# Column order of the streamed adaLN weights for groups B and C: weight loads, bias load and the store to the scratch tile

A Trainium2 kernel in Tile, reviewed for correctness before it was run.

## The reference

~~~python
import jax, jax.numpy as jnp
from jax import lax
import numpy as np
D_MODEL = 1024
BATCH = 1
SEQ = 128
DEPTH = 1
DEC_BATCH = 1
DEC_SEQ = 1024
PAST_LEN = 128
GRID_W = 64
GLA_HEADS = 4
GLA_DK = D_MODEL // 16
GLA_DV = D_MODEL // 8
GLA_LOWRANK = 16
GLA_GATE_NORM = 16.0
HGRN_HEADS = 4
HGRN_EXPAND = D_MODEL // 8
HGRN_DV = D_MODEL // 8
GLA_KW = GLA_HEADS * GLA_DK
GLA_VW = GLA_HEADS * GLA_DV
HGRN_KW = HGRN_HEADS * HGRN_EXPAND
HGRN_VW = HGRN_HEADS * HGRN_DV
IN_SIZES = (GLA_KW, GLA_KW, GLA_VW, GLA_VW, 2 * GLA_LOWRANK, HGRN_KW, 2 * HGRN_KW, HGRN_VW, HGRN_VW)
IN_WIDTH = GLA_KW * 2 + GLA_VW * 2 + 2 * GLA_LOWRANK + HGRN_KW * 3 + HGRN_VW * 2
FFN_HIDDEN = ((8 * D_MODEL // 3 + 127) // 128) * 128
CONV_W = 3
CHUNK = 16
EPS = 1e-6
kernel_name = 'hybrid_gla_hgrn2_diffusion_step'
def rmsnorm(x, g):
    xf = x.astype(jnp.float32)
    y = xf * lax.rsqrt(jnp.mean(xf * xf, axis=-1, keepdims=True) + EPS)
    return (y * g.astype(jnp.float32)).astype(x.dtype)
def chunk_gated_linear(q, k, v, log_f, s0):
    B, H, T, DK = q.shape
    DV = v.shape[-1]
    N = T // CHUNK
    f32 = jnp.float32
    q = q.astype(f32).reshape(B, H, N, CHUNK, DK)
    k = k.astype(f32).reshape(B, H, N, CHUNK, DK)
    v = v.astype(f32).reshape(B, H, N, CHUNK, DV)
    b = jnp.cumsum(log_f.astype(f32).reshape(B, H, N, CHUNK, DK), axis=3)
    b_last = b[:, :, :, -1:, :]
    lower = jnp.tril(jnp.ones((CHUNK, CHUNK), dtype=bool))[:, :, None]
    rel = b[:, :, :, :, None, :] - b[:, :, :, None, :, :]
    decay = jnp.exp(jnp.where(lower, rel, -jnp.inf))
    scores = jnp.einsum('bhnid,bhnijd,bhnjd->bhnij', q, decay, k)
    o_intra = jnp.einsum('bhnij,bhnjv->bhniv', scores, v)
    q_in = q * jnp.exp(b)
    k_out = k * jnp.exp(b_last - b)
    f_chunk = jnp.exp(b_last[:, :, :, 0, :])
    def step(S, xs):
        qc, kc, vc, fc = xs
        o = jnp.einsum('bhcd,bhdv->bhcv', qc, S)
        S = fc[..., None] * S + jnp.einsum('bhcd,bhcv->bhdv', kc, vc)
        return S, o
    xs = (jnp.moveaxis(q_in, 2, 0), jnp.moveaxis(k_out, 2, 0), jnp.moveaxis(v, 2, 0), jnp.moveaxis(f_chunk, 2, 0))
    s_final, o_inter = lax.scan(step, s0.astype(f32), xs)
    o = o_intra + jnp.moveaxis(o_inter, 0, 2)
    return o.reshape(B, H, T, DV), s_final
def bidir_scan(q, k_fwd, k_bwd, v, logf_fwd, logf_bwd, s0_fwd, s0_bwd):
    flip = lambda t: jnp.flip(t, axis=2)
    o_f, s_f = chunk_gated_linear(q, k_fwd, v, logf_fwd, s0_fwd)
    o_b, s_b = chunk_gated_linear(flip(q), flip(k_bwd), flip(v), flip(logf_bwd), s0_bwd)
    return o_f + flip(o_b), s_f, s_b
def to_heads(t, n):
    B, T, W = t.shape
    return t.reshape(B, T, n, W // n).transpose(0, 2, 1, 3)
def hybrid_mixer(h, s_gla, s_hgrn, w_in, w_gla_up, b_gla, lb, gla_norm, hgrn_norm, w_out):
    B, T, _ = h.shape
    offsets = np.cumsum(IN_SIZES)[:-1].tolist()
    q_a, k_a, v_a, g_a, lr_a, q_b, f_b, i_b, g_b = jnp.split(h @ w_in, offsets, axis=-1)
    lr = lr_a.reshape(B, T, 2, GLA_LOWRANK)
    alpha_logit = jnp.einsum('btdr,drk->dbtk', lr, w_gla_up) + b_gla[:, None, None, :]
    log_alpha = jax.nn.log_sigmoid(alpha_logit.astype(jnp.float32)) / GLA_GATE_NORM
    qa = to_heads(q_a, GLA_HEADS) * (GLA_DK ** -0.5)
    ka = to_heads(k_a, GLA_HEADS)
    va = to_heads(v_a, GLA_HEADS)
    o_a, sa_f, sa_b = bidir_scan(qa, ka, ka, va, to_heads(log_alpha[0], GLA_HEADS), to_heads(log_alpha[1], GLA_HEADS), s_gla[:, 0], s_gla[:, 1])
    o_a = rmsnorm(o_a.transpose(0, 2, 1, 3).astype(h.dtype), gla_norm) * jax.nn.silu(g_a).reshape(B, T, GLA_HEADS, GLA_DV)
    f_raw = f_b.reshape(B, T, 2, HGRN_KW).astype(jnp.float32)
    log_f = jnp.logaddexp(jnp.log(lb), jnp.log1p(-lb) + jax.nn.log_sigmoid(f_raw))
    i_gate = -jnp.expm1(log_f)
    qb = to_heads(q_b, HGRN_HEADS)
    vb = to_heads(i_b, HGRN_HEADS)
    o_h, sb_f, sb_b = bidir_scan(qb, to_heads(i_gate[:, :, 0], HGRN_HEADS), to_heads(i_gate[:, :, 1], HGRN_HEADS), vb, to_heads(log_f[:, :, 0], HGRN_HEADS), to_heads(log_f[:, :, 1], HGRN_HEADS), s_hgrn[:, 0], s_hgrn[:, 1])
    o_h = rmsnorm(o_h.transpose(0, 2, 1, 3).astype(h.dtype), hgrn_norm) * jax.nn.silu(g_b).reshape(B, T, HGRN_HEADS, HGRN_DV)
    merged = jnp.concatenate([o_a.reshape(B, T, GLA_VW), o_h.reshape(B, T, HGRN_VW)], axis=-1)
    new_gla = jnp.stack([sa_f, sa_b], axis=1).astype(s_gla.dtype)
    new_hgrn = jnp.stack([sb_f, sb_b], axis=1).astype(s_hgrn.dtype)
    return merged @ w_out, new_gla, new_hgrn
def dw_conv(u, conv_w, conv_b, grid):
    B, T, C = u.shape
    if grid:
        rows = T // GRID_W
        img = u.reshape(B, rows, GRID_W, C)
        out = lax.conv_general_dilated(img, conv_w[:, :, None, :], (1, 1), 'SAME', dimension_numbers=('NHWC', 'HWIO', 'NHWC'), feature_group_count=C)
        out = out.reshape(B, T, C)
    else:
        out = lax.conv_general_dilated(u, conv_w[CONV_W // 2][:, None, :], (1,), 'SAME', dimension_numbers=('NWC', 'WIO', 'NWC'), feature_group_count=C)
    return out + conv_b
def conv_ffn(h, w_up, conv_w, conv_b, w_down, grid):
    u = dw_conv(h @ w_up, conv_w, conv_b, grid)
    gate, up = jnp.split(u, 2, axis=-1)
    return (jax.nn.silu(gate) * up) @ w_down
def trunk_layer(x, mod, s_gla, s_hgrn, norm1, norm2, w_in, w_gla_up, b_gla, lb, gla_norm, hgrn_norm, w_out, w_ffn_up, ffn_conv, b_ffn_conv, w_ffn_down, grid):
    shift1, scale1, gate1, shift2, scale2, gate2 = jnp.split(mod, 6, axis=-1)
    h = rmsnorm(x, norm1) * (1 + scale1) + shift1
    mix, new_gla, new_hgrn = hybrid_mixer(h, s_gla, s_hgrn, w_in, w_gla_up, b_gla, lb, gla_norm, hgrn_norm, w_out)
    x = x + gate1 * mix
    h = rmsnorm(x, norm2) * (1 + scale2) + shift2
    x = x + gate2 * conv_ffn(h, w_ffn_up, ffn_conv, b_ffn_conv, w_ffn_down, grid)
    return x, new_gla, new_hgrn
def setup_inputs(seed: int = 0) -> dict:
    key = jax.random.key(seed)
    ks = jax.random.split(key, 24)
    n = lambda i, shape: jax.random.normal(ks[i], shape, jnp.float32)
    return {
        'x_prompt': n(0, (BATCH, SEQ, D_MODEL)),
        'x_sample': n(1, (DEC_BATCH, DEC_SEQ, D_MODEL)),
        'state_gla': 0.5 * n(2, (DEC_BATCH, DEPTH, 2, GLA_HEADS, GLA_DK, GLA_DV)),
        'state_hgrn': 0.5 * n(3, (DEC_BATCH, DEPTH, 2, HGRN_HEADS, HGRN_EXPAND, HGRN_DV)),
        'c': n(4, (DEC_BATCH, D_MODEL)),
        'c_ctx': n(5, (D_MODEL,)),
        'w_ada': 0.5 * D_MODEL ** -0.5 * n(6, (DEPTH, D_MODEL, 6 * D_MODEL)),
        'b_ada': 0.02 * n(7, (DEPTH, 6 * D_MODEL)),
        'norm1': 1.0 + 0.02 * n(8, (DEPTH, D_MODEL)),
        'norm2': 1.0 + 0.02 * n(9, (DEPTH, D_MODEL)),
        'w_in': D_MODEL ** -0.5 * n(10, (DEPTH, D_MODEL, IN_WIDTH)),
        'w_gla_up': GLA_LOWRANK ** -0.5 * n(11, (DEPTH, 2, GLA_LOWRANK, GLA_KW)),
        'b_gla': 0.1 * n(12, (DEPTH, 2, GLA_KW)),
        'hgrn_lb': 0.5 * n(13, (DEPTH + 1, 2, HGRN_KW)),
        'gla_norm': 1.0 + 0.02 * n(14, (DEPTH, GLA_DV)),
        'hgrn_norm': 1.0 + 0.02 * n(15, (DEPTH, HGRN_DV)),
        'w_out': D_MODEL ** -0.5 * n(16, (DEPTH, D_MODEL, D_MODEL)),
        'w_ffn_up': D_MODEL ** -0.5 * n(17, (DEPTH, D_MODEL, 2 * FFN_HIDDEN)),
        'ffn_conv': (CONV_W * CONV_W) ** -0.5 * n(18, (DEPTH, CONV_W, CONV_W, 2 * FFN_HIDDEN)),
        'b_ffn_conv': 0.02 * n(19, (DEPTH, 2 * FFN_HIDDEN)),
        'w_ffn_down': FFN_HIDDEN ** -0.5 * n(20, (DEPTH, FFN_HIDDEN, D_MODEL)),
        'final_norm': 1.0 + 0.02 * n(21, (D_MODEL,)),
    }
def reference(x_prompt, x_sample, state_gla, state_hgrn, c, c_ctx, w_ada, b_ada, norm1, norm2, w_in, w_gla_up, b_gla, hgrn_lb, gla_norm, hgrn_norm, w_out, w_ffn_up, ffn_conv, b_ffn_conv, w_ffn_down, final_norm):
    lb_all = jnp.cumsum(jax.nn.softmax(hgrn_lb.astype(jnp.float32), axis=0), axis=0)
    bp = x_prompt.shape[0]
    zero_gla = jnp.zeros((bp, 2, GLA_HEADS, GLA_DK, GLA_DV), state_gla.dtype)
    zero_hgrn = jnp.zeros((bp, 2, HGRN_HEADS, HGRN_EXPAND, HGRN_DV), state_hgrn.dtype)
    xp, xs = x_prompt, x_sample
    gla_states, hgrn_states = [], []
    for l in range(DEPTH):
        mod_ctx = (jax.nn.silu(c_ctx) @ w_ada[l] + b_ada[l])[None, None, :]
        mod_lat = (jax.nn.silu(c) @ w_ada[l] + b_ada[l])[:, None, :]
        layer_w = (norm1[l], norm2[l], w_in[l], w_gla_up[l], b_gla[l], lb_all[l], gla_norm[l], hgrn_norm[l], w_out[l], w_ffn_up[l], ffn_conv[l], b_ffn_conv[l], w_ffn_down[l])
        xp, sg, sh = trunk_layer(xp, mod_ctx, zero_gla, zero_hgrn, *layer_w, grid=False)
        gla_states.append(sg)
        hgrn_states.append(sh)
        xs, _, _ = trunk_layer(xs, mod_lat, state_gla[:, l], state_hgrn[:, l], *layer_w, grid=True)
    y_prompt = rmsnorm(xp, final_norm)
    y_sample = rmsnorm(xs, final_norm)
    new_state_gla = jnp.stack(gla_states, axis=1)
    new_state_hgrn = jnp.stack(hgrn_states, axis=1)
    return (y_prompt, y_sample, new_state_gla, new_state_hgrn)
_drawn_inputs = setup_inputs
def setup_inputs(seed=0):
    import zlib
    import numpy as np
    out = dict(_drawn_inputs(seed))
    spreads = {}
    factors = {'state_gla': 8.0,
     'state_hgrn': 7.513,
     'norm2': 8.0,
     'gla_norm': 8.0,
     'hgrn_norm': 8.0,
     'b_ffn_conv': 8.0,
     'final_norm': 2.749}
    for name, (base, spread) in spreads.items():
        noise = np.random.default_rng([zlib.crc32(name.encode()), seed]).standard_normal(out[name].shape)
        drawn = base * np.exp(spread * noise) if base else spread * noise
        out[name] = __import__('jax').numpy.asarray(drawn.astype(out[name].dtype))
    for name, factor in factors.items():
        out[name] = (out[name] * factor).astype(out[name].dtype)
    return out
~~~

## The kernel before

This version passed the check below.

Parts that the change does not touch are left out, as marked.

~~~python
from contextlib import ExitStack, nullcontext
from itertools import chain
import concourse.bass as bass
import concourse.tile as tile
from concourse import mybir
from concourse._compat import with_exitstack
F32 = mybir.dt.float32
F32R = mybir.dt.float32r
BF16 = mybir.dt.bfloat16
U8 = mybir.dt.uint8
AF = mybir.ActivationFunctionType
ALU = mybir.AluOpType
PSUM = bass.MemoryType.PSUM
DRAM = bass.MemoryType.DRAM
P = 128
D = 1024
NS = 1024
NT = 1152
NTILE = 9
KT = 8
BL = 384
NHID = 22
NPAIR = 11
HID = 2816
GRID = 64
BURST_AHEAD = 1000
NLOW = 5
LB = 32
NROW = 16
EPS = 1e-6
def aps(t, off, dims, p0=0, p1=P):
    b = t[p0:p1, off : off + 1]
    return bass.AP(b.tensor, b.offset, [list(b.ap[0])] + [list(d) for d in dims])
def flat(t):
    n = len(t.shape)
# ... lines 36 to 40 left out
def kernel_body(ctx: ExitStack, tc: tile.TileContext, ins, outs, stop=None):
    nc = tc.nc
    y_prompt, y_sample, new_gla, new_hgrn = outs
    def pool(stack, name, bufs, space=None, side=None):
# ... lines 45 to 47 left out
        return stack.enter_context(tc.tile_pool(name=name, bufs=bufs, reuse_waits="tile", **kw))
    mm = nc.tensor.matmul
    anchor = {}
    def after(key):
# ... lines 52 to 60 left out
    masks = mixc.tile([P, 7, P], U8, name="masks")
    low_masks = mixc.tile([P, NLOW, LB], U8, name="low_masks")
    ident = const.tile([P, P], F32, name="ident")
    mhalf = const.tile([P, 1], F32, name="mhalf")
    nc.gpsimd.memset(mhalf, -0.5)
    one_c = const.tile([P, 1], F32, name="one_c")
    nc.gpsimd.memset(one_c, 1.0)
    scr_merged = [[dram.tile([P, 2, 2, BL], F32, name=f"scr_m{p}_{b}") for b in range(3)] for p in range(4)]
    scr_wo = [dram.tile([P, 2, D], F32, name=f"scr_wo{f}") for f in range(8)]
    scr_x1 = [dram.tile([P, D], F32, name=f"scr_x1_{t}") for t in range(NTILE)]
    scr_pre = [dram.tile([P, D], F32, name=f"scr_pre_{t}") for t in range(6)]
    scr_lr = [dram.tile([P, BL], F32, name=f"scr_lr{b}") for b in range(3)]
    scr_mod = {g: dram.tile([P, 512], F32, name=f"scr_mod{g}") for g in "BC"}
    scr_g = [dram.tile([P, NT], F32, name=f"scr_g{c}") for c in range(NHID)]
    scr_s = [dram.tile([P, 4, 512], F32, name=f"scr_s{j}") for j in range(NPAIR)]
    scr_up = [dram.tile([P, 8, 512], F32, name=f"scr_up{x}") for x in "hl"]
    scr_t = [dram.tile([NPAIR, P, 512], F32, name=f"scr_t{i}") for i in range(4)]
# ... lines 78 to 86 left out
    def load_w(srcs, shape, eng, high=nc.scalar):
# ... lines 88 to 91 left out
        else:
            wp = turn("w")
            raw = turn("raw").tile([P] + shape, F32, name="raw", tag="raw")
            hi = wp["h"].tile([P] + shape, F32R, name="wh", tag="wh")
            lo = wp["l"].tile([P] + shape, F32R, name="wl", tag="wl")
# ... lines 97 to 113 left out
    def reload_w_out(f):
        slots["n"] += 1
        wp = turn("w")
        hi = wp["h"].tile([P, D], F32R, name="wh", tag="wh")
        lo = wp["l"].tile([P, D], F32R, name="wl", tag="wl")
# ... lines 119 to 138 left out
    w_down = ins["w_ffn_down"][0]
    w_ada = ins["w_ada"][0]
    seq = []
    def seq_cols(c):
# ... lines 143 to 186 left out
    PRODUCTS = {
# ... lines 188 to 230 left out
            if k >= pos["issued"]:
                pos["got"].append(seq[k][1]())
                pos["issued"] = k + 1
            k += 1
    def next_w():
        prefetch_w()
        while pos["used"] in stored:
            pos["used"] += 1
            prefetch_w()
        pos["used"] += 1
        return pos["got"][pos["used"] - 1]
    def next_ws(n):
        prefetch_w()
        pos["used"] += n
        return pos["got"][pos["used"] - n : pos["used"]]
    es_ps1 = ExitStack()
    ps_lv = pool(es_ps1, "ps_lv", 2, PSUM)
    ps_x = pool(es_ps1, "ps_x", 1, PSUM)
    ps_a = pool(es_ps1, "ps_a", 1, PSUM)
    ps_o = pool(es_ps1, "ps_o", 2, PSUM)
    ps_mm = pool(es_ps1, "ps_mm", 2, PSUM)
    es_h = ExitStack()
    hp = pool(es_h, "h1", 48, side="right")
    es1 = ExitStack()
    pjp = pool(es1, "pj", 13)
    es0 = ExitStack()
    rowp = pool(es0, "rows", 1)
    wap_ = pool(es0, "wa", 12)
    xp = pool(es0, "x", 3)
    tp = pool(es0, "t", 7)
    crow = rowp.tile([16, P], F32, name="crow")
    nc.sync.dma_start(crow[0:8, :], ins["c_ctx"].rearrange("(k p) -> k p", p=P))
    nc.sync.dma_start(crow[8:16, :], ins["c"].rearrange("o (k p) -> (o k) p", p=P))
    nc.sync.dma_start(ident, ins["ident"])
    modr = {}
    def load_bias(gi, g):
        nc.vector.memset(modr[g], 0.0)
        t = modr[g][:, :]
        pitch = list(t.ap[0])[0]
        for v in range(2):
            dst = bass.AP(t.tensor, t.offset + v * pitch, [[32 * pitch, 4], [1, 512]])
            nc.scalar.dma_start(dst, ins["b_ada"][0, gi * 2048 : (gi + 1) * 2048].rearrange("(j n) -> j n", j=4))
    csil = rowp.tile([16, P], F32, name="csil")
    nc.scalar.activation(csil, crow, AF.Sigmoid)
    nc.vector.tensor_tensor(csil, csil, crow, op=ALU.mult)
    cT = mixc.tile([P, KT, 32], F32, name="cT")
    nc.vector.memset(cT, 0.0)
    pt = ps_x.tile([P, 512], F32, name="x", tag="x")
    nc.tensor.transpose(pt[:, 0:16], csil, ident[0:16, 0:16])
    nc.vector.tensor_copy(cT[:, :, 0:2], pt[:, 0:16].rearrange("p (v k) -> p k v", v=2))
    def ada_mm(ps, piece, kt, js):
        for i, j in enumerate(js):
            mm(
                ps[32 * j : 32 * j + 32, :],
                cT[:, kt, :],
                piece[:, i * 512 : (i + 1) * 512],
                start=(kt == 0),
                stop=(kt == KT - 1),
                skip_group_check=True,
            )
    modc = {}
    def ada_finish(g, ps):
        nc.vector.tensor_tensor(modr[g], ps, modr[g], op=ALU.add)
    def ada_cols(g, js, dst):
        if g == "A":
            pt = ps_x.tile([P, 4, P], F32, name="x", tag="x")
        else:
            pt = ps_a.tile([P, 512], F32, name="ada", tag="ada").rearrange("p (q n) -> p q n", q=4)
        for q in range(4):
            nc.tensor.transpose(pt[:, q, :], modr[g][:, q * P : (q + 1) * P], ident)
        for jj, j in enumerate(js):
            nc.vector.tensor_copy(dst[:, 4 * jj : 4 * jj + 4, :], pt[:, :, 32 * j : 32 * j + 2])
    vrow = rowp.tile([P, P], F32, name="vrow")
    nc.vector.memset(vrow, 0.0)
    r = 0
    col = {}
    for nm, ap, n in (
        ("norm1", ins["norm1"].rearrange("o (k p) -> (o k) p", p=P), 8),
        ("norm2", ins["norm2"].rearrange("o (k p) -> (o k) p", p=P), 8),
        ("b_gla", ins["b_gla"].rearrange("o d (k p) -> (o d k) p", p=P), 4),
        ("lb", ins["hgrn_lb"].rearrange("l d (k p) -> (l d k) p", p=P), 16),
        ("gla_norm", ins["gla_norm"], 1),
# ... lines 313 to 318 left out
    vcol = const.tile([P, P], F32, name="vcol")
    x_in = {}
    def load_x(t):
        x_in[t] = (xp if t > 5 else wap_).tile([P, D], F32, name="xt", tag="xt" if t > 5 else "wa")
        nc.sync.dma_start(x_in[t], x_src(t))
    def rstd_of(sq_pool, x, tag, junk=None):
        if junk is None:
            junk = sq_pool.tile([P, D], BF16, name="junk", tag="junk" + tag, bufs=1)
        st = sq_pool.tile([P, 2], F32, name="st", tag="st" + tag, bufs=4)
# ... lines 328 to 334 left out
    modA = [rowp.tile([2 * 32, 512], F32, name=f"modA{i}") for i in range(2)]
    for i in range(2):
        nc.vector.memset(modA[i], 0.0)
        t = modA[i][:, :]
        pitch = list(t.ap[0])[0]
        for v in range(2):
            dst = bass.AP(t.tensor, t.offset + v * pitch, [[32 * pitch, 2], [1, 512]])
            nc.scalar.dma_start(
                dst, ins["b_ada"][0, 0:2048].rearrange("(j h n) -> h j n", j=2, h=2)[i]
            )
    psA = []
    for i in range(2):
        ps = (ps_a, ps_mm)[i].tile([2 * 32, 512], F32, name="ada", tag=("ada", "mm")[i])
        psA.append(ps)
        for kt in range(KT):
            wa = wap_.tile([P, 2, 512], F32, name="wa", tag="wa")
            nc.sync.dma_start(
                wa, w_ada[kt * P : (kt + 1) * P, 0:2048].rearrange("p (j h n) -> p h j n", j=2, h=2)[:, i]
            )
            for j in range(2):
# ... lines 355 to 368 left out
    wlr = rowp.tile([P, KT, 32], F32, name="wlr")
# ... lines 370 to 375 left out
    pt = ps_x.tile([P, 512], F32, name="x", tag="x")
    nc.tensor.transpose(pt[:, 0:P], vrow, ident)
    nc.vector.tensor_copy(vcol, pt[:, 0:P])
    s1 = [mixc.tile([P, 4, 2], F32, name=f"s1_{i}") for i in range(2)]
    b1 = [mixc.tile([P, 4, 2], F32, name=f"b1_{i}") for i in range(2)]
    def ada_first(i):
        nc.vector.tensor_tensor(modA[i], psA[i], modA[i], op=ALU.add)
        pt = ps_x.tile([P, 4, P], F32, name="x", tag="x")
        for q in range(4):
            nc.tensor.transpose(pt[:, q, 0:64], modA[i][:, q * P : (q + 1) * P], ident[0:64, 0:64])
        nc.vector.tensor_copy(b1[i], pt[:, :, 0:2])
        for v in range(2):
# ... lines 388 to 396 left out
    lbt = mixc.tile([P, 4, 8], F32, name="lbt")
# ... lines 398 to 405 left out
    lb_c = mixc.tile([P, 8], F32, name="lb_c")
    om_c = mixc.tile([P, 8], F32, name="om_c")
    nc.vector.tensor_tensor(lb_c, lbt[:, 1, :], lbt[:, 3, :], op=ALU.mult)
    nc.vector.tensor_tensor(om_c, lbt[:, 2, :], lbt[:, 3, :], op=ALU.mult)
    def modulate(g, xns, s, b, hi, lo, psum, tpool, lo_eng, each=None, t_act=(), kts=range(KT)):
        for kt in kts:
            pool_, tag = psum[kt % len(psum)]
            pt = pool_.tile([P, BL], F32, name="x", tag=tag)
            for i in range(3):
                nc.tensor.transpose(pt[:, i * P : (i + 1) * P], xns[i][:, kt * P : (kt + 1) * P], ident)
            t = tpool.tile([P, BL], F32, name="tt", tag="tt")
            parts = [(0, BL, 1)] if g < 2 else [(0, 2 * P, 1), (2 * P, BL, 0)]
# ... lines 418 to 432 left out
    h1h = [[hp.tile([P, BL], F32R, name=f"h1h{k}", tag="h") for _ in range(3)] for k in range(KT)]
    h1l = [[hp.tile([P, BL], F32R, name=f"h1l{k}", tag="h") for _ in range(3)] for k in range(KT)]
    def proj_d(w, b):
        hi, lo = w
        ps = ps_mm.tile([P, BL], F32, name="mm", tag="mm")
# ... lines 438 to 443 left out
    def new_pj(nm):
        return pjp.tile([P, BL], F32, name=nm, tag="pj")
# ... lines 446 to 450 left out
    for g in (2, 1, 0):
# ... lines 452 to 455 left out
        plr = ps_mm.tile([P, BL], F32, name="mm", tag="mm")
# ... lines 457 to 491 left out
        lrs = tp.tile([P, BL], F32, name="lrs", tag="lrs", bufs=1)
# ... lines 493 to 505 left out
    mraw = wap_.tile([P, 7, P], F32, name="mraw", tag="wa")
# ... lines 507 to 511 left out
    s2 = const.tile([P, KT, 2], F32, name="s2")
    b2 = const.tile([P, KT, 2], F32, name="b2")
# ... lines 514 to 524 left out
    BN = [slice(b * BL, (b + 1) * BL) for b in range(3)]
    ORDER = (2, 1, 0)
    T_ORDER = (6, 7, 8, 3, 4, 5, 0, 1, 2)
    def proj_d_steps(w, b, done):
        hi, lo = w
        ps = ps_mm.tile([P, BL], F32, name="mm", tag="mm")
# ... lines 531 to 538 left out
    def proj_t_steps(w, t, done):
        ps = ps_mm.tile([P, 2 * P], F32, name="mm", tag="mm")
# ... lines 541 to 558 left out
    def v_steps(into):
        w = next_w()
        vs = [vp.tile([P, NTILE, P], F32, name="v", tag="v") for _ in range(2)]
# ... lines 562 to 579 left out
    D_COLS, V_COLS = 9 * KT * BL, 3 * NTILE * KT * 2 * P
# ... lines 581 to 595 left out
    F_ORDER = (0, 1, 3, 5, 4, 2, 6)
    FIRST = [(half, f) for f in F_ORDER[:5] for half in range(2)] + [(half, f) for half in range(2) for f in F_ORDER[5:]]
    LAST = [(half, f) for p in ((2, 3), (4, 5)) for half in range(2) for f in p]
    LAST += [(half, f) for half in range(2) for f in (0, 1, 6)]
    IN_ORDER = [(half, f) for half in range(2) for f in range(7)]
    placed = []
    BEHIND = {
# ... lines 603 to 610 left out
    def fill_steps():
        early = []
        for f in range(2):
            early.append(qp.tile([P, 2, BL], F32R, name="me", tag="Q"))
# ... lines 615 to 617 left out
        mh7 = late.tile([P, 3, 2, BL], F32R, name="mh7", tag="mh7")
        conv_c.append(late.tile([P, 396], F32, name="convc"))
        gate1[1] = late.tile([P, D], F32, name="gate1_1", tag="gate")
# ... lines 621 to 625 left out
        for g in "BC":
            modr[g] = rawp.tile([P, 512], F32, name="modr", tag="raw")
            nc.sync.dma_start(modr[g], scr_mod[g])
        def load_merged(b, p):
            if p < 3:
                t = mht.tile([P, 2, 2, BL], F32R, name="mh", tag="mh")
                nc.sync.dma_start(t.bitcast(F32), scr_merged[p][b])
            else:
                t = mhs.tile([P, 1, 2, BL], F32R, name="mh6", tag="mh6")
# ... lines 635 to 642 left out
        wos = {f: wop.tile([P, 2, D], F32R, name="wo", tag=f"wo{f}") for f in (3, 5, 4, 6)}
# ... lines 644 to 657 left out
        for j in range(2):
            rr = 32 * j + 1
            nc.sync.dma_start(gate[:, j * 512 : (j + 1) * 512], scr_mod["B"][rr : rr + 1, :].to_broadcast([P, 512]))
        for b in range(2):
            if b == 1:
                ms = [load_merged(b, p) for p in range(4)]
            for i in range(3):
                t = 3 * b + i
                xs = flat(vp.tile([P, NTILE, P], F32, name="v", tag="v"))
# ... lines 667 to 671 left out
                for half, f in order:
                    cs = slice(half * 512, (half + 1) * 512)
                    if f == first:
                        pss[half] = ps_mm.tile([P, 512], F32, name="mm", tag="mm")
# ... lines 676 to 680 left out
                    if f == 6:
                        e = evp.tile([P, 512], F32, name="ev", tag="ev")
# ... lines 683 to 686 left out
                if t == 0:
                    cv = ins["ffn_conv"].rearrange("o a b (k p) -> (o a b k) p", p=P)
                    cr = flat(vp.tile([P, NTILE, P], F32, name="v", tag="v"))
# ... lines 690 to 692 left out
                if t == 2:
                    pt = ps_a.tile([P, 512], F32, name="ada", tag="ada").rearrange("p (j n) -> p j n", j=4)
                    for j in range(4):
                        nc.tensor.transpose(pt[:, j, 0:99], cr[0:99, j * P : (j + 1) * P], ident[0:99, 0:99])
                    nc.vector.tensor_copy(conv_c[0].rearrange("p (j n) -> p j n", j=4), pt[:, :, 0:99])
                if t == 4:
# ... lines 699 to 701 left out
    FILL_COLS = 12 * 21 * 512
    REST_COLS = FILL_COLS // 3
# ... lines 704 to 730 left out
    GOALS = [0] + [c * D_COLS for c in (5.5, 11.5, 18.1, 23.7, 28.6)] + [30 * D_COLS + FILL_COLS - REST_COLS]
    wupp = pool(es1, "wup", 1)
    def start_group(u):
        if u.gla:
            u.wup = wupp.tile([P, 2, P], F32, name="wup4", tag="wup")
# ... lines 736 to 743 left out
        for d, st, c in ((0, u.stf, 0), (1, u.stb, 7)):
            st[c] = stp.tile([P, P], F32, name="st", tag="st")
            nc.sync.dma_start(st[c], src[d])
    def gates(u, b):
        fb = fbp.tile([P, 2, BL], F32, name="fb", tag="fb")
        k = kp.tile([P, 2, BL], F32, name="k", tag="k")
        if u.gla:
            lrs = op_.tile([P, BL], F32, name="lr", tag="on")
            nc.sync.dma_start(lrs, scr_lr[b])
            pss, bcs = [], []
            for d in range(2):
                ps = ps_o.tile([P, BL], F32, name="o", tag="o")
# ... lines 756 to 783 left out
        k0 = flat(sp.tile([P, 3, P], F32, name="k0", tag="S"))
        nc.gpsimd.tensor_tensor(k0, k[:, 0, :], k[:, 1, :], op=ALU.add)
        return fb, k, k0
    def levels(u, b, fb, k, k0):
        q = u.q[b]
        Q = qp.tile([P, 2, BL], F32, name="Q", tag="Q")
        Qf_, kf_, ff_ = flat(Q), flat(k), flat(fb)
        nc.vector.tensor_tensor(Q, fb, q.unsqueeze(1).to_broadcast([P, 2, BL]), op=ALU.mult)
        S = [sp.tile([P, 3, P], F32, name="S", tag="S") for _ in u.heads]
        SL = [S_[:, :, 0:LB] for S_ in S]
# ... lines 794 to 796 left out
        def mixed(src, lev):
            h, NB = halves(lev)
            t = mp.tile([P, BL], F32, name="m15", tag="m15")
# ... lines 800 to 825 left out
        def burst(*parts):
            widths = [LB << max(lev - NLOW, 0) for lev, _, _ in parts]
            pss = [ps_lv.tile([P, 3 * sum(widths)], F32, name="lv", tag="lv") for _ in u.heads]
# ... lines 829 to 832 left out
            last = anchor.get("paced")
            with tc.high_priority(offset=BURST_AHEAD):
                for (lev, keys, src), got in zip(parts[::-1], strips[::-1]):
                    for i in range(3):
# ... lines 837 to 868 left out
        for lev in (1, 3, 5):
# ... lines 870 to 881 left out
            if lev == 5:
                tl = sm.tile([P, 2, 3], F32, name="tl", tag="tl")
# ... lines 884 to 887 left out
    def state_steps(u, b, k):
        tl = u.tot[b]
        for i in (2, 1, 0):
# ... lines 891 to 893 left out
            pku = ps_x.tile([P, 4, P], F32, name="x", tag="x")
            pk, pu = pku[:, 0:2, :], pku[:, 2:4, :]
            for d in need:
                nc.tensor.transpose(pk[:, d, :], k[:, d, i * P : (i + 1) * P], ident)
            kts = ktp.tile([P, 2, P], F32, name="kt", tag="kt")
            d0, d1 = need[0], need[-1] + 1
# ... lines 900 to 906 left out
            if c == 8:
                for d in range(2):
                    o = stp.tile([P, P], F32, name="st", tag="st")
                    nc.scalar.activation(o, pu[:, d, :], AF.Copy)
                    nc.gpsimd.dma_start(u.new(d), o)
            else:
                if 0 in need:
                    u.stf[c + 1] = stp.tile([P, P], F32, name="st", tag="st")
                    nc.scalar.activation(u.stf[c + 1], pu[:, 0, :], AF.Copy)
                if 1 in need:
                    u.stb[c - 1] = stp.tile([P, P], F32, name="st", tag="st")
# ... lines 918 to 930 left out
    def out_first(u, i, b):
        r0, r1 = u.heads[i]
        S, Q = u.res[b][0][i], u.res[b][1]
        po = ps_o.tile([P, 3, P], F32, name="o", tag="o")
# ... lines 935 to 943 left out
    def out_norm(u, po):
        on = (pjp if u is groups[5] else op_).tile([P, 3, P], F32, name="on", tag="pj" if u is groups[5] else "on")
        ss = sm.tile([P, 2, 3], F32, name="ss", tag="ss")
# ... lines 947 to 953 left out
    def out_inter(u, b):
        Q = u.res[b][1]
        pos_ = [ps_o.tile([P, 3, P], F32, name="o", tag="o") for _ in u.heads]
# ... lines 957 to 977 left out
    def out_second(u, i, b, on):
        pt = ps_o.tile([P, BL], F32, name="o", tag="o")
        for j in range(3):
            anchor["turned"] = nc.tensor.transpose(pt[:, j * P : (j + 1) * P], on[:, j, :], ident)
        rs = flat(on)
        nc.vector.tensor_tensor(rs, pt, u.g[i][b], op=ALU.mult)
# ... lines 984 to 987 left out
        if u is groups[2] or u is groups[4]:
            hi = flat(vp.tile([P, NTILE, P], F32R, name="hi", tag="v"))[:, 0:BL]
        else:
            hi = op_.tile([P, BL], F32R, name="hi", tag="on")
# ... lines 992 to 1002 left out
                pos_ = out_inter(u, b)
                yield "full", first
                ons = out_scores(u, b, pos_)
                for i, on in enumerate(ons):
                    yield "full", second
                    out_second(u, i, b, on)
            return
        before = None
        for b in range(3):
            yield "full", 3 + b
            on = out_first(u, 0, b)
            if before is not None:
                yield "full", 4 + b
                out_second(*before)
            before = (u, 0, b, on)
        yield "full", 7
        out_second(*before)
    class Steps:
        def __init__(self, it):
            self.it = it
            self.next = next(it, None)
        def step(self, kind, slot=99):
            if self.next is None or self.next[0] != kind or self.next[1] > slot:
                return False
            self.next = next(self.it, None)
            return True
        def drain(self):
            while self.next is not None:
                self.step(self.next[0])
    ada_todo = [(g, kt, half) for g in "BC" for kt in range(KT) for half in range(2)]
    ada_ps = {}
    ada_open = []
    def ada_load(spare=False):
        if ada_todo:
            g, kt, half = ada_todo.pop(0)
            if spare:
                piece = flat(vp.tile([P, NTILE, P], F32, name="v", tag="v"))[:, 0:1024]
                piece = piece.rearrange("p (j n) -> p j n", j=4)
            else:
                piece = rawp.tile([P, 4, 256], F32, name="raw", tag="raw")
            n0 = "ABC".index(g) * 2048
            src = w_ada[kt * P : (kt + 1) * P, n0 : n0 + 2048].rearrange("p (j h n) -> p h j n", j=4, h=2)
            nc.sync.dma_start(piece, src[:, half])
            ada_open.append((g, kt, half, piece))
    def ada_product():
        if not ada_open:
            return
        g, kt, half, piece = ada_open.pop(0)
        if kt == 0 and half == 0:
            ada_ps[g] = ps_a.tile([P, 512], F32, name="ada", tag="ada")
        for j in range(4):
            mm(
                ada_ps[g][32 * j : 32 * j + 32, half * 256 : (half + 1) * 256],
                cT[:, kt, :],
                piece[:, j, :],
                start=(kt == 0 and half == 0),
                stop=(kt == KT - 1 and half == 1),
                skip_group_check=True,
            )
        if kt == KT - 1 and half == 1:
            modr[g] = rawp.tile([P, 512], F32, name="modr", tag="raw")
            load_bias("ABC".index(g), g)
            nc.vector.tensor_tensor(modr[g], ada_ps[g], modr[g], op=ALU.add)
            nc.gpsimd.dma_start(scr_mod[g], modr[g])
    def drain(it):
        for _ in it:
            pass
    steps, streamed = all_steps(), 0
    def stream(goal, after):
        nonlocal streamed
        while streamed < goal:
            with tc.issue_after(after.ins) if after is not None else nullcontext():
                got = next(steps, None)
            if got is None:
                return
            streamed += got
    none = Steps(iter(()))
    states, outs_, ready = none, none, None
    for n, u in enumerate(groups):
        if not u.gla:
            u.v = [u.vpair[u.hd % 2]]
        if n == 0:
            start_group(u)
            ready = gates(u, 2)
        if n == 5:
            anchor.pop("paced")
        for bi, b in enumerate(ORDER):
            fb, k, k0 = ready
            lv = levels(u, b, fb, k, k0)
            for slot in range(8):
                at = 8 * bi + slot
                if n == 5 and at in BEHIND["burst"]:
                    anchor["paced"] = placed[BEHIND["burst"][at]]
                last = anchor["mm"] = next(lv)
                if (2, 0, 6) <= (n, bi, slot) < (5, 0, 0) and slot % 2 == 0:
                    with tc.issue_after(last.ins):
                        with tc.high_priority(offset=BURST_AHEAD):
                            ada_product()
                        ada_load(spare=(n, bi) >= (2, 2))
                with tc.issue_after(last.ins):
                    outs_.step("half", at)
                    with behind("product", n, at):
                        states.step("product")
                if slot == 5 and (b > 0 or n < 5):
# ... lines 1107 to 1149 left out
    def prepare_up():
        r = {}
        for row in (1, 2):
            t = rawp.tile([P, 2, 512], F32, name="up0", tag="raw")
# ... lines 1154 to 1161 left out
        def split(nm, place, keep):
            hi = fbp.tile([P, 512], F32R, name="up_hi", tag="fb")
            lo = fbp.tile([P, 512], F32R, name="up_lo", tag="fb") if keep else r[place].bitcast(F32R)
            run("act", lambda: nc.scalar.activation(hi, r[place], AF.Copy))
            run("dve", lambda: split_lo(nc.vector, lo, r[place], hi))
            for i, t in enumerate((hi, lo)):
                nc.gpsimd.dma_start(scr_up[i][:, UP0.index(nm)], t.bitcast(F32))
        def in_place(to, a, b, op):
            run("dve", lambda: nc.vector.tensor_tensor(r[to], r[a], r[b], op=op))
        split("22", "22", True)
        split("21", "21", True)
# ... lines 1173 to 1186 left out
    es_t.close()
    modr.clear()
    es_ps1.close()
    wpb = {"h": pool(es_w, "wh2", 1), "l": pool(es_w, "wl2", 1)}
# ... lines 1191 to 1197 left out
    accs = {i: acce.tile([P, NT], F32, name=f"acc{i}") for i in (0, 2)}
    es_h2 = ExitStack()
    HB = {"h": {}, "l": {}}
    h2a = pool(es_h2, "h2a", 1, side="right")
    for nm in ("b11", "b21"):
        for x in "hl":
            HB[x][nm] = h2a.tile([P, 4, 512], F32R, name=f"{nm}{x}")
    RAW = {
        (i, j): h2a.tile([P, 4, 512], F32, name=f"rb{i}{j}", tag=f"r{i}{j}") for j in (1, 0) for i in range(2)
# ... lines 1207 to 1213 left out
    modr["B"] = mbq.tile([P, 704], F32, name="modrB")[:, 0:512]
    nc.sync.dma_start(modr["B"], scr_mod["B"])
    xaq = pool(es2, "xa", 1)
    es2b = ExitStack()
    x4q = pool(es2b, "x4", 1)
    mhq = pool(es2b, "mh", 1)
    def gate_bc(t, js, v, halves=(0, 1)):
        for half in halves:
            j = js[half]
            pt = ps_p.tile([P, 512], F32, name="x", tag="x")
            rr = 32 * j + v
            run("pe", lambda: mm(pt, ident[:, rr : rr + 1].to_broadcast([P, P]), modr["B"], start=True, stop=True))
            run("act", lambda: nc.scalar.activation(t[:, half * 512 : (half + 1) * 512], pt, AF.Copy))
    def scaled(kt, v, dst, src, on_act=None):
        if kt % 2 if on_act is None else on_act:
            run("act", lambda: nc.scalar.activation(
                dst, src, AF.Identity, scale=s2[:, kt, v : v + 1], bias=b2[:, kt, v : v + 1]
            ))
        else:
            run("dve", lambda: nc.vector.tensor_scalar(
                dst, src, s2[:, kt, v : v + 1], b2[:, kt, v : v + 1], op0=ALU.mult, op1=ALU.add
            ))
    pieces = (slice(0, 256), slice(256, 512))
# ... lines 1237 to 1248 left out
    X_IN = {2: "xa", 3: "xb", 6: "xa", 7: "xb", 8: "xa"}
    X_OUT = ["n0", "n1", "n2", "n3", "n4", "n2", "n0", "n1", "n3"]
    def load_xt(t):
        if t in X_IN:
            q = xaq if X_IN[t] == "xa" else xbq
            xts[t] = q.tile([P, D], F32, name="xt2", tag=X_IN[t])
        else:
            xts[t] = rawp.tile([P, D], F32, name="xt2", tag="raw")
        nc.sync.dma_start(xts[t], scr_pre[t] if t < 6 else x_src(t))
    def load_mh(t):
        mh = mhs_[t] = mhq.tile([P, 7, 2, P], F32R, name="mh", tag=f"mh{t % 2}")
# ... lines 1260 to 1263 left out
    def new_xn(t):
        q = {"n3": xaq, "n4": x4q}.get(X_OUT[t], xnq)
        xns[t] = q.tile([P, D], F32, name="xn2", tag=X_OUT[t])
# ... lines 1267 to 1284 left out
    def turn3(g, kt):
        pt = turned[g, kt] = ps_p.tile([P, BL], F32, name="x", tag="x")
        def fn():
            for i in range(3):
                last = nc.tensor.transpose(pt[:, i * P : (i + 1) * P], xns[3 * g + i][:, kt * P : (kt + 1) * P], ident)
            return last
        run("pe", fn)
# ... lines 1292 to 1298 left out
    def turn2(k2):
        pt = turned[2, k2] = ps_p.tile([P, 2, 256], F32, name="x", tag="x")
        def fn():
            for h in range(2):
                kt = 2 * k2 + h
                for i in range(2):
                    last = nc.tensor.transpose(pt[:, h, i * P : (i + 1) * P], xns[6 + i][:, kt * P : (kt + 1) * P], ident)
            return last
        run("pe", fn)
    def modulate2(kt):
        scaled(kt, 1, RAW[kt // 4, 1][:, kt % 4, 256:512], turned[2, kt // 2][:, kt % 2, :], on_act=True)
    def turn_prompt():
        for q in range(2):
            pt = turned["p", q] = ps_p.tile([P, 4, P], F32, name="x", tag="x")
            def fn():
                for j in range(4):
                    kt = 4 * q + j
                    last = nc.tensor.transpose(pt[:, j, :], xns[8][:, kt * P : (kt + 1) * P], ident)
                return last
            run("pe", fn)
# ... lines 1319 to 1322 left out
    def head7(t):
        us[t] = ps_u.tile([P, D], F32, name="u", tag="u")
# ... lines 1325 to 1333 left out
    HEADS = {6: (1, 2, 3, 4, 5, 6, 7, 0), 7: (0, 1, 2, 3, 4, 5, 6, 7), 8: (7, 3, 4, 5, 6, 1, 2, 0)}
    def heads(t, n0, n1):
        if n0 == 0:
            us[t] = ps_u.tile([P, D], F32, name="u", tag="u")
        def product(at):
# ... lines 1339 to 1345 left out
            return last
        for at in range(n0, n1):
            run("pe", lambda: product(at))
    load_mh(6)
# ... lines 1350 to 1426 left out
    gate1[0] = again["late"].tile([P, D], F32, name="gate1_0", tag="gate")
# ... lines 1428 to 1439 left out
    def in_wo(nm, fs):
        for x, f in zip("hl", fs):
            HB[x][nm] = wot.tile([P, 4, 512], F32R, name=f"{nm}{x}", tag=f"wo{f}")
# ... lines 1443 to 1463 left out
    p1_t = h2t1.tile([P, 512], F32, name="cp1")
    for x in "hl":
        HB[x]["t1"] = h2t1.tile([P, 4, 512], F32R, name=f"t1{x}")
# ... lines 1467 to 1482 left out
    ra = wup.tile([P, 2072], F32, name="ra")[:, 24:2072].rearrange("p (s k c) -> p s k c", s=4, k=4)
    sr = wup.tile([P, 4, 4, P], F32, name="sr")
    again["p"] = sr[:, 2:4].rearrange("p s k c -> p (s k) c")
    W = {k: wup.tile([P, 9, 4, P], F32R, name=f"wu{k}") for k in "hl"}
    es3 = ExitStack()
    accp = pool(es3, "acc", 1)
    accs.update({i: accp.tile([P, NT], F32, name=f"acc{i}") for i in (1, 3)})
    tmp.update({i: accs[i][:, 0:1024].rearrange("p (k n) -> p k n", k=4) for i in (1, 3)})
    h2t = pool(es_t1, "h2t", 1, side="right")
    HB["l"]["p"] = h2t.tile([P, KT, P], F32R, name="pl")
    u2p5 = h2t.tile([P, 2, 512], F32, name="u2p5")
# ... lines 1494 to 1515 left out
    SLOT = plan_slots([dict(zip(("21", "22", "11", "12", "s1", "s4", "s2", "s3"), (6, 7, 4, 0, 3, 8, 2, 5)))])
    def sorted_by_slot(c, names):
        return sorted(names, key=lambda nm: SLOT[c][nm])
    def at(c, nm):
        if nm in ("11", "12", "21", "22"):
            row = nm[0]
            return ra[:, 2 * (row == "2") + sorted_by_slot(c, (row + "1", row + "2")).index(nm)]
        return sr[:, 0 if nm == "s1" else 3 if nm == "s3" else 1 + sorted_by_slot(c, ("s4", "s2")).index(nm)]
    def load_row(c, row):
        for half in range(2):
# ... lines 1526 to 1545 left out
    def weight_sums(c, eng):
# ... lines 1547 to 1550 left out
        return eng.tensor_tensor(r["s3"], r["11"], r["21"], op=ALU.subtract)
    def up_product(dst, c, a, b, start, stop, kts=range(4)):
        n = 3 * kts[0]
        for kt in kts:
            for x, y in (("h", "h"), ("h", "l"), ("l", "h")):
                last = mm(
                    dst,
                    w_slot(c, a, x)[:, kt, :],
                    HB[y][b][:, kt, :],
# ... lines 1560 to 1565 left out
    W0 = again["late"].tile([P, 2, 2, 4, P], F32R, name="w0", tag="mh7")
    W0 = {x: W0[:, i] for i, x in enumerate("hl")}
    def w_slot(c, nm, x):
        if c == 0 and nm[0] == "1":
            return W0[x][:, int(nm[1]) - 1]
        return W[x][:, SLOT[c][nm]]
    def load_first(nm, dst=None):
        for i, x in enumerate("hl"):
            to = dst[x] if dst else W[x][:, SLOT[0][nm]]
            nc.sync.dma_start(flat(to).bitcast(F32), scr_up[i][:, UP0.index(nm)])
    for nm in ("11", "12"):
        load_first(nm, {x: w_slot(0, nm, x) for x in "hl"})
# ... lines 1578 to 1581 left out
    def new_tiles(nm, i):
        for x, j in (("h", 0), ("l", 1)):
            HB[x][nm] = h2a.tile([P, 4, 512], F32R, name=f"{nm}{x}", tag=f"r{i}{j}")
# ... lines 1585 to 1600 left out
    def prompt_end():
        F = u[0][0]
# ... lines 1603 to 1608 left out
        run("dve", lambda: split_lo(nc.vector, HB["l"]["p"], again["p"], HB["h"]["p"]))
    def second_sum(to, a, b, op, eng):
        return eng.tensor_tensor(at(1, to), at(1, a), at(1, b), op=op)
    def second_weights():
        load_row(2, 2)
# ... lines 1614 to 1622 left out
    def first_sums():
        F, S = u[0]
# ... lines 1625 to 1638 left out
    HB["h"]["p"] = again["late"].tile([P, KT, P], F32R, name="ph", tag="gate")
# ... lines 1640 to 1732 left out
    def up(c, p, kts=range(4)):
        if p in (2, 3, 5):
            Z, Y = u[c][0][:, 0:512], u[c][0][:, 512:NS]
        else:
            X = u[c][1][:, 0:512]
# ... lines 1738 to 1770 left out
    FIXED = range(2, NHID)
# ... lines 1772 to 1778 left out
    def turn_prompt(c):
        pp = ps_p.tile([P, 2, P], F32, name="x", tag="x")
        def turned():
            for i in range(2):
                last = nc.tensor.transpose(pp[:, i, :], pt_t[:, i * P : (i + 1) * P], ident)
            return last
        chained(turned)
        up_first = SLOT[c]["21"] < SLOT[c]["11"]
        return (pp[:, 1 if up_first else 0, :], c, acc[c][0]), (pp[:, 0 if up_first else 1, :], 22 + c, acc[c][1])
    def add_to(dst, a, nm):
        return nc.vector.tensor_tensor(dst, a, copies[nm], op=ALU.add)
    def fixed_rest(c):
        gate_p, up_p = turn_prompt(c)
# ... lines 1792 to 1830 left out
    def prompt_columns(c):
        pp = ps_p.tile([P, 2, P], F32, name="x", tag="x")
        def turned():
            for i in range(2):
                last = nc.tensor.transpose(pp[:, i, :], pt_t[:, i * P : (i + 1) * P], ident)
            return last
        chained(turned)
# ... lines 1838 to 1870 left out
    for c in range(NHID + 1):
        n = c + 1 if c + 1 < NHID else None
        if c < NHID:
            acc[c] = conv_tiles(c)
            u[c] = [ps_u.tile([P, NS], F32, name="u", tag="u")]
        if c == 0:
            u[0].append(ps_u.tile([P, NS], F32, name="u", tag="u"))
# ... lines 1878 to 1915 left out
        pks[c] = ps_p.tile([P, 2 * P], F32, name="x", tag="x")
        if c > 0:
# ... lines 1918 to 1920 left out
            u[c].append(ps_u.tile([P, NS], F32, name="u", tag="u"))
# ... lines 1922 to 1944 left out
        F, S = u[c]
# ... lines 1946 to 1972 left out
        if c == 0:
            late = again["late"].tile([P, 2304], F32, name="late", tag="mh7")
# ... lines 1975 to 2021 left out
    slots["fixed"] += [tuple(wpc.tile([P, D], F32R, name=f"w{k}{i}") for k in "hl") for i in range(3)]
    slots["raws"] = [flat(t[:, 2 * i : 2 * i + 2]) for t in (ra, sr) for i in range(2)]
    slots["raws"] += [wpc.tile([P, D], F32, name=f"raw{i}") for i in range(2)]
# ... lines 2025 to 2031 left out
    fn = gpp.tile([P, D], F32, name="fn")
    gate2 = {}
    def load_gates():
        for v in (1, 0):
            gate2[v] = gpp.tile([P, D], F32, name=f"gate2_{v}")
            for half in range(2):
                rr = 32 * (2 + half) + v
                with tc.issue_after(anchor["load"].ins):
                    nc.sync.dma_start(gate2[v][:, HF[half]], scr_mod["C"][rr : rr + 1, :].to_broadcast([P, 512]))
    g_ph = gpp.tile([P, NHID, P], F32R, name="g_ph")
    g_pl = gpp.tile([P, NHID, P], F32R, name="g_pl")
# ... lines 2043 to 2052 left out
    def load_y(t):
        ys[t] = yp.tile([P, D], F32, name=f"y{t}", tag=f"y{4 if t == 8 else t}")
        with tc.issue_after(anchor["load"].ins):
            nc.sync.dma_start(ys[t], scr_x1[t])
        sq[t] = smp.tile([P, 5], F32, name=f"sq{t}", tag=f"sq{t}")
    HF = (lo_f, hi_f)
    def add_gated(t, half, src, op=ALU.add, cs=None):
        fs = cs or HF[half]
        w = fs.stop - fs.start
        e = ep.tile([P, 512], F32, name="e", tag="e")[:, 0:w]
        nc.vector.tensor_tensor(e, src, gate2[0 if t == 8 else 1][:, fs], op=ALU.mult)
        return nc.vector.tensor_tensor(ys[t][:, fs], ys[t][:, fs], e, op=op)
    def square(t, half, cs=None, to=None):
        fs = cs or HF[half]
        to = half if to is None else to
        junk = ep.tile([P, 512], BF16, name="junk2", tag="junk2")[:, 0 : fs.stop - fs.start]
        nc.scalar.activation(junk, ys[t][:, fs], AF.Square, accum_out=sq[t][:, to : to + 1])
    def finish_root(t, first, parts=None):
        q = sq[t]
# ... lines 2072 to 2114 left out
    def copy_bank(into, nm):
        def done(i):
            into[i] = cp.tile([P, 512], F32, name=nm, tag=nm)
            nc.scalar.activation(into[i], xb[i], AF.Copy)
        return done
    def bank(pool_, nm):
        return [p.tile([P, 512], F32, name=nm, tag=nm) for p in pool_ for _ in range(2)]
# ... lines 2122 to 2126 left out
    def with_copy(t, half, src, into, op):
        def done(i):
            e = ep.tile([P, 512], F32, name="e", tag="e")
# ... lines 2130 to 2168 left out
    def last_piece(i, cs):
        fs = slice(512 + cs.start, 512 + cs.stop)
        added = add_gated(i, 1, yb[i][:, cs], cs=fs)
        square(i, 1, cs=fs, to=1 if cs.start == 0 else 4)
        if cs.start:
            with tc.issue_after(added.ins):
# ... lines 2175 to 2178 left out
_INS = [
    "x_prompt", "x_sample", "state_gla", "state_hgrn", "c", "c_ctx", "w_ada", "b_ada", "norm1", "norm2",
    "w_in", "w_gla_up", "b_gla", "hgrn_lb", "gla_norm", "hgrn_norm", "w_out", "w_ffn_up", "ffn_conv",
    "b_ffn_conv", "w_ffn_down", "final_norm",
]
_OUTS = [
# ... lines 2185 to 2203 left out
def build(nc, shapes, outs_kind="ExternalOutput", stop=None):
    ins = {
        n: nc.dram_tensor(f"in_{n}_dram", s, dt, kind="ExternalInput").ap() for n, (s, dt) in shapes.items()
    }
    outs = [
        nc.dram_tensor(f"out_{i}_dram", s, F32, kind="ExternalOutput").ap() for i, (s, _) in enumerate(_OUTS)
# ... lines 2210 to 2224 left out
~~~

## The change

The products for modulation groups B and C stream `w_ada` in half pieces, and each piece used to gather four separate 256-column runs per row. The change makes each half piece one contiguous run of 1024 columns, so that a row loads as a single 4 KiB stretch. The bias is loaded in the same permuted order, and four stores put the sum back into the old column order in `scr_mod`, so later readers of `scr_mod` stay as they are.

~~~diff
--- before.py
+++ after.py
@@ -267,10 +267,12 @@
         nc.vector.memset(modr[g], 0.0)
         t = modr[g][:, :]
         pitch = list(t.ap[0])[0]
         for v in range(2):
-            dst = bass.AP(t.tensor, t.offset + v * pitch, [[32 * pitch, 4], [1, 512]])
-            nc.scalar.dma_start(dst, ins["b_ada"][0, gi * 2048 : (gi + 1) * 2048].rearrange("(j n) -> j n", j=4))
+            dst = bass.AP(t.tensor, t.offset + v * pitch, [[32 * pitch, 4], [256, 2], [1, 256]])
+            nc.scalar.dma_start(
+                dst, ins["b_ada"][0, gi * 2048 : (gi + 1) * 2048].rearrange("(h j n) -> j h n", h=2, j=4)
+            )
     csil = rowp.tile([16, P], F32, name="csil")
     nc.scalar.activation(csil, crow, AF.Sigmoid)
     nc.vector.tensor_tensor(csil, csil, crow, op=ALU.mult)
     cT = mixc.tile([P, KT, 32], F32, name="cT")
@@ -1039,11 +1041,10 @@
                 piece = flat(vp.tile([P, NTILE, P], F32, name="v", tag="v"))[:, 0:1024]
                 piece = piece.rearrange("p (j n) -> p j n", j=4)
             else:
                 piece = rawp.tile([P, 4, 256], F32, name="raw", tag="raw")
-            n0 = "ABC".index(g) * 2048
-            src = w_ada[kt * P : (kt + 1) * P, n0 : n0 + 2048].rearrange("p (j h n) -> p h j n", j=4, h=2)
-            nc.sync.dma_start(piece, src[:, half])
+            n0 = "ABC".index(g) * 2048 + half * 1024
+            nc.sync.dma_start(piece, w_ada[kt * P : (kt + 1) * P, n0 : n0 + 1024].rearrange("p (j n) -> p j n", j=4))
             ada_open.append((g, kt, half, piece))
     def ada_product():
         if not ada_open:
             return
@@ -1062,9 +1063,13 @@
         if kt == KT - 1 and half == 1:
             modr[g] = rawp.tile([P, 512], F32, name="modr", tag="raw")
             load_bias("ABC".index(g), g)
             nc.vector.tensor_tensor(modr[g], ada_ps[g], modr[g], op=ALU.add)
-            nc.gpsimd.dma_start(scr_mod[g], modr[g])
+            to = scr_mod[g].rearrange("(h a r) (b n) -> a b r h n", h=2, a=2, b=2)
+            for j in range(4):
+                nc.gpsimd.dma_start(
+                    to[j // 2, j % 2], modr[g][32 * j : 32 * j + 32, :].rearrange("r (h n) -> r h n", h=2)
+                )
     def drain(it):
         for _ in it:
             pass
     steps, streamed = all_steps(), 0
~~~

## The check

The check is the build for the chip, then a run in the instruction-level simulator with its race detector on. The run must end, and the outputs must be finite and agree with the reference within bounds. The ways it can end:

A. it passes
B. a data race: two accesses to the same memory (SBUF, PSUM or DRAM) that nothing orders, a PSUM bank conflict among them
C. a semaphore race: a wait that different increments can meet, or an increment or clear that is not ordered with a wait and can change what the wait sees
D. deadlock or hang: instructions wait on each other for ever, whether the build finds the cycle, the simulator stops, or the run times out
E. NaN or inf turns up in an output or on the way
F. wrong values: finite, but they differ from the reference by more than the check allows
G. a read of memory that was never written or still holds another tile's data, or an access out of bounds
H. the build refuses the kernel: no space, an operand or instruction that the hardware rules do not allow, or a check of the builder such as low-precision accumulation
I. the chip stops the program with an error

## The review, before the run

The main risk is a permutation that does not close, so the index algebra comes first.

**Old layout.** `"p (j h n) -> p h j n"` put group column `512*j + 256*half + n` at PSUM row `32*j + v`, column `256*half + n`. `scr_mod[g]` therefore held group column `512*J + x` at row `32*J + v`, column `x`.

**New products.** The piece for `half` starts at `n0 = index*2048 + half*1024` and is split `"p (j n) -> p j n"`. PSUM row `32*j + v`, column `256*half + n` now holds group column `C = 1024*half + 256*j + n`. The last piece of group C ends at 4096 + 1024 + 1024 = 6144, the exact width of `w_ada`.

**Bias.** The source `"(h j n) -> j h n"` with h=2, j=4 gives strides 256, 1024, 1. The destination dims `[[32 * pitch, 4], [256, 2], [1, 256]]` place `b[1024*h + 256*j + n]` at row `32*j + v`, column `256*h + n`. This matches the products. Both sides have shape [4, 2, 256], and the destination still takes its partitions from dim 0 alone, as the Trainium skill's page on SBUF requires.

**Store.** `C // 512 = 2*h + j//2`, and `C % 512 = 256*(j%2) + n`. The view `"(h a r) (b n) -> a b r h n"` addresses row `64*h + 32*a + r`, column `256*b + n`, and is taken at `a = j//2`, `b = j%2`. Row `32*(2h + a) + r` is exactly row block J.

Spot check: j=3, h=1, n=0 is C=1792, so J=3 and x=256. The store has a=1, b=1 and writes row 96 + r, column 256. That is correct.

The four stores each write 32×2×256 elements, 65536 in all, which is 128×512 with no overlap and no hole. No byte of `scr_mod` is left unwritten.

**Readers.** `fill_steps` reloads `modr[g]` from `scr_mod[g]` for both groups. The gate broadcasts, `modrB` for `gate_bc`, and `load_gates` with row `32 * (2 + half) + v` all read `scr_mod` in its old layout.

The SBUF tile `modr[g]` made in `ada_product` is now permuted. A direct reader of it before the reload would see the wrong columns. No shown line is such a reader; `ada_cols` is generic, and its B and C calls lie in omitted lines. The reload of both groups in `fill_steps` strongly suggests that they follow it. This place deserves the least trust.

Group A uses `modA` and its own loads, which are unchanged.

**Ordering.** Tile derives the waits. Each store reads `modr[g]` after the vector add, and the release of the `raw` slot depends on all four stores. Reads of the DRAM tile must wait for every overlapping store. The stores interleave in address range but are disjoint in bytes. A conservative tracker would only serialise them on the gpsimd queue. The two bias loads already write interleaved rows of one tile.

**PSUM.** The matmul code is untouched. For each quadrant, `start` is set only at kt 0, half 0. It clears the bits of the bank, and half 1 then overwrites its own columns. The order of summation per element is the same, so rounding does not move.

**Slots and deadlock.** Tile allocations and first-write order are unchanged: `raw` [P, 4, 256], or the first 1024 of 1152 elements in the `v` slot. Six more gpsimd DMAs are issued in total, all waiting on work that already preceded the old store.

**Build.** Every DMA side has three dims with a contiguous 1 KiB last run, or better. `.rearrange` directly on a tile appears elsewhere (`ps_a.tile(...).rearrange`), and partial integer indexing does too (`src[:, half]`). The small doubt is splitting the leading dim of a DRAM tile, which is ordinary for DRAM access patterns. There is no cast, so the queue choice remains legal.

Chances: A 0.89, B 0.02, C 0.01, D 0.02, E 0.005, F 0.03, G 0.01, H 0.01, I 0.005.

Forecast: A.

## The result

The version passed the check. It also gave the right result on a Trainium2 chip.

## Which parts matter

Each of these was run through the same check:

- the change without its part at lines 271 to 272 (from `dst = bass.AP(t.tensor, t.offset + v * pitch, [[32 * pitch, 4], [1, 51`) of the kernel before: gave wrong values ("output 0 (1, 128, 1024): relative error 1.178e-01 (under 2e-2 is asked for); farthest at (0, 99, 143): 14.595847129821777 for 11.830638885498047 / output 1 (1, 1024, 1024): relative error 1.313e-01 (under 2e-2 is asked for); farthest at (0, 697, 613): -19.52378273010254 for -23.38874626159668 / output 2 (1, 1, 2, 4, 64, 128): relative error 9.475e-07 (under 2e-2 is asked for); farthest at (0, 0, 0, 2, 9, 84): -7.6113362312316895 for -7.611424922943115")
- the change without its part at lines 1043 to 1045 (from `n0 = "ABC".index(g) * 2048`) of the kernel before: gave wrong values ("output 0 (1, 128, 1024): relative error 1.345e+00 (under 2e-2 is asked for); farthest at (0, 23, 143): 22.612991333007812 for -10.889348983764648 / output 1 (1, 1024, 1024): relative error 1.353e+00 (under 2e-2 is asked for); farthest at (0, 538, 98): -12.085549354553223 for 27.255111694335938 / output 2 (1, 1, 2, 4, 64, 128): relative error 9.475e-07 (under 2e-2 is asked for); farthest at (0, 0, 0, 2, 9, 84): -7.6113362312316895 for -7.611424922943115")
- the change without its part at lines 1066 to 1066 (from `nc.gpsimd.dma_start(scr_mod[g], modr[g])`) of the kernel before: gave wrong values ("output 0 (1, 128, 1024): relative error 1.344e+00 (under 2e-2 is asked for); farthest at (0, 104, 880): 14.829123497009277 for -15.806755065917969 / output 1 (1, 1024, 1024): relative error 1.374e+00 (under 2e-2 is asked for); farthest at (0, 207, 939): 17.783823013305664 for -20.310144424438477 / output 2 (1, 1, 2, 4, 64, 128): relative error 9.475e-07 (under 2e-2 is asked for); farthest at (0, 0, 0, 2, 9, 84): -7.6113362312316895 for -7.611424922943115")

## Why

The change re-labels which modulation column sits where in three places, and the three cancel. The review derived this by index algebra, and the runs with a part left out confirm that each of the three is needed.

**Products.** With `n0 = "ABC".index(g) * 2048 + half * 1024` and `"p (j n) -> p j n"`, row `32*j + v`, column `256*half + n` of `ada_ps[g]` holds group column `1024*half + 256*j + n`. Before, it held `512*j + 256*half + n`. The two agree only where `256*j = 768*half`, that is at (j, half) = (0, 0) and (3, 1). The other six of the eight 256-column blocks move. The run with the old load and the rest of the change fails with relative errors of 1.345 and 1.353 on outputs 0 and 1.

**Bias.** The destination `[[32 * pitch, 4], [256, 2], [1, 256]]` and the source `"(h j n) -> j h n"` put `b[1024*h + 256*j + n]` on the same element as its product. With the old bias load, six of eight blocks add the wrong bias. That run fails at 0.118 and 0.131. The smaller error fits a `b_ada` drawn at 0.02 times a normal.

**Store.** `to[j // 2, j % 2]` addresses row `64*h + 32*(j // 2) + r`, column `256*(j % 2) + n`. For group column `1024*h + 256*j + n`, that is row block `2*h + j // 2`, the old layout. The four stores write 32 × 2 × 256 elements each, 65,536 in all, which is the whole of the 128 × 512 tile. The plain store in place of the four fails at 1.344 and 1.374. Swapping the two indices, `to[j % 2, j // 2]`, would exchange the places of j = 1 and j = 2; not run.

**Group A.** Output 2 keeps an error of 9.475e-07 in all three partial runs. It depends on `shift1` and `scale1`, which are group A and use `modA`. This fits damage confined to the groups that were touched.

**Readers.** The gate readers shown take `scr_mod`, or a tile reloaded from it, as `gate_bc` does after `nc.sync.dma_start(modr["B"], scr_mod["B"])`. `ada_cols` reads `modr[g]`, which `fill_steps` reloads from `scr_mod[g]`, but its calls for B and C lie in lines left out. The SBUF tile in `ada_product` is permuted, so a direct reader of it would see moved columns. The passing outputs speak against any such reader in the lines left out.

**Ordering.** A row of `scr_mod` now comes from two stores. Row 33 of group B, for `gate1`, has its first 256 columns from j = 2 and the rest from j = 3. A reader must wait for both, and the `raw` slot may be reused only after all four. Tile derives these waits from its access history, and the race detector found nothing. A hand-written wait on the first store alone would be a race; not run.

**PSUM.** The matmul lines are unchanged. Each quadrant has one `start`, at `kt == 0 and half == 0`. The Trainium skill's page on PSUM says this clears the bits of the whole bank in that quadrant. The first matmul of half 1 then overwrites its own columns.

The evidence does not settle whether the longer 4 KiB runs save time; no timing is shown.

## On a chip

This version also gave the right result on a Trainium2 chip, so the values are not left open there. What stays open is whether the contiguous loads outweigh the six extra stores in time; nothing shown measures it. The Trainium skill's page on DMA gives each DMA a roughly fixed cost of about 2 µs whatever its size, which does not settle the question.

## The review in hindsight

The forecast was right. The deciding step was the store algebra, "`C // 512 = 2*h + j//2`, and `C % 512 = 256*(j%2) + n`", together with the count of 65,536 elements without a hole. The three partial runs fail in outputs 0 and 1, as the algebra for products, bias and store together says they must when one of the three is missing.

There is one loose citation in the reasoning. For the bias destination the review cites the SBUF page's rule that partitions come from dim 0 alone. That page states its rule for compute engines and requires dim 0 to step exactly one row, while this destination steps `32 * pitch`; for DMA queues it points to the DMA page. The rule that applies is the DMA one: the partition comes from dim 0, and later steps run inside that partition's row. Here 256 and 1 stay inside the 512-element row. The conclusion holds, and the step of 32 partitions was already in the version before.

The place named as least trusted, a direct reader of the permuted `modr[g]`, was a fair one. It rested on the reload in `fill_steps`, and the pass bears it out.

## What to carry to other kernels

When a load is re-laid to be contiguous, write the old and the new index map as formulas and compose every stage: products, any operand added to them, and the store that restores the order. The runs here show that leaving out any one of the three gives finite but wrong values. Compare the size of the errors too: the small bias gave about 0.12 where the products gave about 1.3, so a slip in a small operand can hide under a loose bound. An output that does not depend on the touched part, like output 2 here, helps to confine the fault.
